# Transformer block: gated linear attention, spatial gating, adaptive norms, convolutional feed-forward network

A Trainium2 kernel in Tile, and a series of changes to it. Each change is traced through the code, then its result is given.

The kernel runs one backbone block over 512 tokens of width 1024. Weights stream from DRAM through `raw` tiles, and `stream_split` cuts each block into a high part `wh` (ScalarE) and a low part `wl` (VectorE), from which three matmuls form one product. The five gate projections and the down projection use a seven-product block scheme: sums of weight quarters are built in DRAM by accumulating GpSimd DMAs in `sums_build`, or added in SBUF, while `hx_sum` builds the matching activation sums for the gates that read `hx`. `weights()` paces building, splitting and loading by spec index. Tile orders instructions by their tile accesses and slots, and `in_order`, `behind_last` and `behind_pe` add ordering edges of their own.

## The inputs

The reference program's inputs, by name, type and shape:

~~~text
x: float32 [1, 512, 1024]
c: float32 [1, 1024]
ctx: float32 [1, 256, 1024]
c_ctx: float32 [1024]
w_ada: float32 [1, 1024, 6144]
b_ada: float32 [1, 6144]
norm1_g: float32 [1, 1024]
norm2_g: float32 [1, 1024]
w_in: float32 [1, 1024, 7200]
sgu_ln_g: float32 [1, 1024]
sgu_ln_b: float32 [1, 1024]
sgu_w: float32 [1, 8, 128, 128]
sgu_b: float32 [1, 8, 128]
gla_w2: float32 [1, 2, 16, 512]
gla_b2: float32 [1, 2, 512]
gla_norm_g: float32 [1, 1024]
w_br_a: float32 [1, 1024, 1024]
w_br_b: float32 [1, 1024, 1024]
w_o: float32 [1, 1024, 1024]
ffn_w_up: float32 [1, 1024, 5632]
ffn_conv_w: float32 [1, 3, 3, 2816]
ffn_conv_b: float32 [1, 2816]
ffn_w_down: float32 [1, 2816, 1024]
final_norm_g: float32 [1024]
~~~

## The kernel

This version passes the check below. Parts that the changes do not touch are left out, as marked.

~~~python
from contextlib import ExitStack
import concourse.bass as bass
import concourse.tile as tile
from concourse import mybir
from concourse.masks import make_identity
from concourse._compat import with_exitstack
F32 = mybir.dt.float32
F32R = mybir.dt.float32r
BF16 = mybir.dt.bfloat16
U32 = mybir.dt.uint32
AF = mybir.ActivationFunctionType
ALU = mybir.AluOpType
AX = mybir.AxisListType
P = 128
D = 1024
S = 512
LC = 256
KT = 8
NH = 4
FF = 2816
FT = 22
GW = 64
EPS = 1e-6
O_U, O_VS, O_Q, O_R, O_GA, O_GB, O_K, O_V, O_LR = 0, 1024, 2048, 2560, 3584, 4608, 5632, 6144, 7168
HEAP = 43
LATE = 26
AHEAD = 4
HALF = (2, 2, 2, 2, 2, 1)
BLOCKS = len(HALF)
ENDS = 4
LEAD = 5
EARLY = 8
SUMS0 = 90
ADA2 = 7
DENSE = 10
SHSC = 6
WT = (1, 1)
RAW = 5
ADDED = 3
@with_exitstack
def backbone_kernel(
    stack: ExitStack,
    tc: tile.TileContext,
    x, c, ctx, c_ctx, w_ada, b_ada, norm1_g, norm2_g, w_in, sgu_ln_g, sgu_ln_b, sgu_w, sgu_b,
    gla_w2, gla_b2, gla_norm_g, w_br_a, w_br_b, w_o, ffn_w_up, ffn_conv_w, ffn_conv_b,
    ffn_w_down, final_norm_g, out,
):
    nc = tc.nc
    V, A, G, T = nc.vector, nc.scalar, nc.gpsimd, nc.tensor
    cp = stack.enter_context(tc.tile_pool(name="cp", bufs=1))
    wp = stack.enter_context(tc.tile_pool(name="wp", bufs=5))
    hp = stack.enter_context(tc.tile_pool(name="hp", bufs=HEAP))
    lp = stack.enter_context(tc.tile_pool(name="lp", bufs=LATE))
    sp = stack.enter_context(tc.tile_pool(name="sp", bufs=8))
    pm = stack.enter_context(tc.tile_pool(name="pm", bufs=4, space=bass.MemoryType.PSUM))
    pg = stack.enter_context(tc.tile_pool(name="pg", bufs=4, space=bass.MemoryType.PSUM))
    dp = stack.enter_context(tc.tile_pool(name="dp", bufs=1, space=bass.MemoryType.DRAM))
    cnt = [0]
    def nm(s):
        cnt[0] += 1
        return f"{s}_{cnt[0]}"
    def heap(shape, dt=F32, s="h"):
        return hp.tile(shape, dt, tag="h", name=nm(s))
    def late(shape, dt=F32, s="l"):
        return lp.tile(shape, dt, tag="l", name=nm(s))
    def small(n, s="s"):
        return sp.tile([P, n], F32, tag=f"sm{n}", name=nm(s))
    def mm():
        return pm.tile([P, 512], F32, tag="mm", name=nm("mm"))
    def gl():
        return pg.tile([P, 512], F32, tag="gl", name=nm("gl"))
    def const(shape, s, dt=F32):
        return cp.tile(shape, dt, tag=s, name=s)
    dma = nc.sync.dma_start
    def traced():
        return nc.cur_bb.bb.instructions
    def in_order(start, *engines):
        last = {}
        for i in traced()[start:]:
            e = i.engine
            if e in engines:
                if e in last:
                    tc.add_manual_dep(i, last[e], mybir.DependencyInfo(
                        mybir.DependencyClass.NoSync, mybir.DependencyReason.DATA), reason="in_order")
                last[e] = i.name
    def behind_pe(f, engine):
        after = next(z for z in reversed(traced()) if z.engine == T.engine)
        start = len(traced())
        f()
        for i in traced()[start:]:
            if i.engine == engine.engine:
                tc.add_manual_dep(i, after.name, mybir.DependencyInfo(
                    mybir.DependencyClass.Sync, mybir.DependencyReason.SCHED_ONLY), reason="behind_pe")
    ident = const([P, P], "ident")
    make_identity(nc, ident)
    ones = const([P, P], "ones")
    G.memset(ones, 1.0)
    maskf = const([P, P], "maskf")
    G.affine_select(out=maskf, in_=ones, pattern=[[1, P]], base=0, channel_multiplier=-1,
                    compare_op=ALU.is_ge, fill=0.0)
    maskb = const([P, P], "maskb")
    G.affine_select(out=maskb, in_=ones, pattern=[[-1, P]], base=0, channel_multiplier=1,
                    compare_op=ALU.is_ge, fill=0.0)
    eps_t = const([P, 1], "eps_t")
    G.memset(eps_t, EPS)
    one_t = const([P, 1], "one_t")
    G.memset(one_t, 1.0)
    masks = (maskf.bitcast(U32), maskb.bitcast(U32))
    r8 = lambda ap: ap.rearrange("(a p) -> a p", p=P)
    adma = nc.scalar.dma_start
    A.preload_act_table_set("natural_log_exp_and_others")
    rows_a = late([72, P], s="rows")
    for o, ap in ((0, c[0]), (8, c_ctx), (16, norm1_g[0]), (24, b_ada[0])):
        adma(rows_a[o:o + ap.shape[0] // P, :], r8(ap))
    def tok_load(ap, n, pool):
        tiles = []
        for t in range(n):
            pair = [pool([P, 512], s="xin") for _ in range(2)]
            for hf in range(2):
                dma(pair[hf], ap[t * P:(t + 1) * P, hf * 512:(hf + 1) * 512])
            tiles.append(pair)
        return tiles
    START = len(traced())
    xin = tok_load(x[0], 4, heap)
    specs = []
    def w_cols(w, c0, n=P, k0=0, kn=KT):
        specs.append((w[k0 * P:(k0 + kn) * P, c0:c0 + n].rearrange("(k p) c -> p k c", p=P), kn, n, 0))
    wi = w_in[0]
    for h in range(1, NH):
# ... lines 130 to 136 left out
    R_AT = len(specs)
    for w_ in (w_br_b, w_o):
        for hf in range(2):
            for k in range(KT // 2):
                w_cols(w_[0], hf * 512, 512, 2 * k, 2)
    for f in range(FT):
        w_cols(ffn_w_up[0], f * P)
        w_cols(ffn_w_up[0], FF + f * P)
    def quarters(w, c0):
        return lambda b, row, col: w[(4 * b + 2 * row) * P:(4 * b + 2 * row + 2) * P,
                                     c0 + col * 512:c0 + (col + 1) * 512]
    def sum_tiles(blocks):
        return [[dp.tile([2 * P, 576], F32, name=nm("sum"))[:, :512] for _ in range(4)] for _ in range(blocks)]
    def w_block(ap, kn=2, back=0):
        specs.append((ap.rearrange("(k p) c -> p k c", p=P), kn, 512, back))
    def quarter(b, row, col):
        r0 = (4 * b + HALF[b] * row) * P
        return ffn_w_down[0][r0:r0 + HALF[b] * P, col * 512:(col + 1) * 512]
    sums = [[dp.tile([n * P, 576], F32, name=nm("sum"))[:, :512] for _ in range(4)] for n in HALF]
    gate_weights = [(quarters(wi, c0), sum_tiles(2)) for c0 in (O_R, O_VS, O_GA, O_GB)]
    gate_weights.append((quarters(w_br_a[0], 0), sum_tiles(2)))
    down_specs, specs = specs, []
    for g, (g_quarter, g_sums) in enumerate(gate_weights):
        for n, f in enumerate((lambda b: g_quarter(b, 0, 0),
                               lambda b: g_quarter(b, 0, 1) if g < ADDED else g_sums[b][0], lambda b: g_sums[b][1],
                               lambda b: g_quarter(b, 1, 0), lambda b: g_sums[b][3], lambda b: g_quarter(b, 1, 1),
                               lambda b: g_sums[b][2])):
            for b in range(2):
                w_block(f(b), back=2 if n == 1 and g < ADDED else 0)
    down_specs[R_AT:R_AT] = specs
    specs = down_specs
    by_block = lambda f, b0=0, b1=BLOCKS: [w_block(f(b), HALF[b]) for b in range(b0, b1)]
    by_block(lambda b: quarter(b, 0, 0))
    by_block(lambda b: sums[b][0])
    by_block(lambda b: sums[b][1])
    by_block(lambda b: quarter(b, 1, 0))
    by_block(lambda b: sums[b][3])
    by_block(lambda b: quarter(b, 1, 1), 0, BLOCKS - ENDS)
    by_block(lambda b: sums[b][2])
    by_block(lambda b: quarter(b, 1, 1), BLOCKS - ENDS)
    def sums_build(quarter, sums, added=False):
        for step in ((((1, (0, 0)), (2, (1, 0)), (3, (0, 1))), ((3, (1, 1)),), ((1, 3),), ((2, 1),)) if added else
                     (((0, (0, 1)), (1, (1, 1)), (2, (1, 0)), (3, (0, 1))), ((0, (0, 0)), (3, (1, 1))),
                      ((1, 0),), ((2, 1),))):
            for b in range(len(sums)):
                for dst, src in step:
                    ap = quarter(b, *src) if isinstance(src, tuple) else sums[b][src]
                    if len(step) > 2:
                        behind_pe(lambda: G.dma_start(sums[b][dst], ap), G)
                    else:
                        behind_pe(lambda: G.dma_start(sums[b][dst], ap, accum_op=ALU.add), G)
                    yield
    def gate_sums():
        for g, z in enumerate(gate_weights):
            yield from sums_build(*z, g < ADDED)
    building = [(SUMS0, sums_build(quarter, sums)), (1, gate_sums())]
    raws, splits, olds = {}, {}, {}
    pos = [0, 0, 0]
    def stream_load(upto):
        while pos[0] < min(upto, len(specs)):
            i = pos[0]
            ap, kn, n, _ = specs[i]
            raw = wp.tile([P, max(kn, 1024 // n), n], F32, tag="raw", name=nm("raw"), bufs=RAW)[:, :kn]
            dma(raw, ap)
            raws[i] = raw
            pos[0] += 1
    def stream_split(upto):
        while pos[1] < min(upto, len(specs)):
            i = pos[1]
            stream_load(i + 1)
            _, kn, n, back = specs[i]
            raw = raws.pop(i)
            if back:
                behind_last(lambda: V.tensor_tensor(raw, raw, olds.pop(i - back), op=ALU.add), V)
            olds[i] = raw
            wh = wp.tile([P, max(kn, 1024 // n), n], F32R, tag="wh", name=nm("wh"))[:, :kn]
            wl = wp.tile([P, max(kn, 1024 // n), n], F32R, tag="wl", name=nm("wl"))[:, :kn]
            A.copy(wh, raw)
            V.tensor_tensor(wl, raw, wh.bitcast(F32), op=ALU.subtract)
            splits[i] = (wh, wl)
            pos[1] += 1
    def split_parts():
        i = pos[1]
        stream_load(i + 1)
        _, kn, n, _ = specs[i]
        raw = raws.pop(i)
        wh = wp.tile([P, max(kn, 1024 // n), n], F32R, tag="wh", name=nm("wh"))[:, :kn]
        wl = wp.tile([P, max(kn, 1024 // n), n], F32R, tag="wl", name=nm("wl"))[:, :kn]
        A.copy(wh, raw)
        splits[i] = (wh, wl)
        pos[1] += 1
        return lambda: V.tensor_tensor(wl, raw, wh.bitcast(F32), op=ALU.subtract)
    def gate_pace(i):
        return i % 3 if i > 45 else i % 4 == 0
    def weights():
        i = pos[2]
        pos[2] += 1
        for at, steps_ in building:
            for _ in range((i >= at and (at > 1 or i < R_AT or gate_pace(i))) + (at <= i < DENSE)):
                next(steps_, None)
        stream_split(i + 2)
        stream_load(i + 1 + AHEAD)
        return splits.pop(i)
    GROUPS = (1, 1, 1, 1, 2, 2)
    NG = len(GROUPS)
    G0 = [sum(GROUPS[:i]) for i in range(NG)]
    fv = [tuple(wp.tile([P, 2, 512], dt, tag=tag, name=nm(tag), **kw)
                for tag, dt, kw in (("raw", F32, dict(bufs=RAW)), ("wh", F32R, {}), ("wl", F32R, {})))
          for _ in range(4)]
    fqk = []
# ... lines 247 to 251 left out
    def ada_load(g):
# ... lines 253 to 255 left out
        for kp in range(KT // nk):
            for kind in range(2):
                t_ = (heap if g in (3, 4) else late)([P, nk, cg], s="wa")
                c0 = kind * D + G0[g] * P
                dma(t_, w_ada[0, kp * nk * P:(kp + 1) * nk * P, c0:c0 + cg].rearrange("(k p) c -> p k c", p=P))
                wa.append(t_)
        return wa
    first_rows = lambda i, c0, n: wi[2 * i * P:(2 * i + 2) * P, c0:c0 + n].rearrange("(k p) c -> p k c", p=P)
    def v_load(i):
        dma(fv[i][0], first_rows(i, O_V, 512))
    def qk_tile():
        fqk.append((heap([P, 2, 2, P], s="qkraw"), late([P, 2, 2, P], F32R, s="qkh"),
                    late([P, 2, 2, P], F32R, s="qkl")))
    def qk_load(i):
        qk_tile()
        for j, c0 in enumerate((O_Q, O_K)):
            dma(fqk[i][0][:, j], first_rows(i, c0, P))
    def one_load(k):
        for j, c0 in enumerate((O_Q, O_K)):
            dma(fqk[k // 2][0][:, j, k % 2], wi[k * P:(k + 1) * P, c0:c0 + P])
        dma(fv[k // 2][0][:, k % 2], wi[k * P:(k + 1) * P, O_V:O_V + 512])
    def rest_load(after):
# ... lines 278 to 284 left out
        for i in traced()[start:]:
            if i.engine == G.engine:
                tc.add_manual_dep(i, after.name, mybir.DependencyInfo(
# ... lines 288 to 306 left out
    in_order(START, nc.sync.engine)
    def behind_last(f, *engines):
        ends = [max(i for i, z in enumerate(traced()) if z.engine == e.engine) for e in engines]
        f()
        for e, i in zip(engines, ends):
            in_order(i, e.engine)
# ... lines 313 to 321 left out
    def drain():
        while bg:
            tick()
    def split_act(src, n=512, s="a", lo_pool=heap, hi_pool=heap, eng=None):
        hi = hi_pool([P, n], F32R, s=s + "h")
        lo = lo_pool([P, n], F32R, s=s + "l")
        (eng or V.tensor_copy)(hi, src)
        V.tensor_tensor(lo, src, hi.bitcast(F32), op=ALU.subtract)
        return hi, lo
    def prod_k(ps, w, acts, k, c0, n):
        wh, wl = w
        ah, al = acts[k]
        for i, (a, b) in enumerate(((wh, ah), (wh, al), (wl, ah))):
            T.matmul(ps, a[:, k, :], b[:, c0:c0 + n], start=(k == 0 and i == 0), stop=(k == KT - 1 and i == 2))
    def prod_cm(ps, w, acts, c0=0, n=512):
        for k in range(KT):
            prod_k(ps, w, acts, k, c0, n)
# ... lines 339 to 345 left out
    def wide_step(ps, w, acts, t, k):
        wh, wl = w
        ah, al = acts[k]
        for i, (a, b) in enumerate(((ah, wh), (ah, wl), (al, wh))):
            T.matmul(ps, a[:, t * P:(t + 1) * P], b[:, k % 2, :], start=(k == 0 and i == 0),
                     stop=(k == KT - 1 and i == 2))
    def wide_tm(acts, done, step, at={}, strict=False):
        pss = [mm() for _ in range(4)]
        for k2 in range(KT // 2):
# ... lines 355 to 376 left out
    def rstd_of(ss, n, dim):
        r = small(n, "rstd")
        A.activation(r, ss, AF.Sqrt, bias=eps_t, scale=1.0 / dim)
        V.reciprocal(r, r)
        return r
    def columns(rows, n, name, bank=mm):
        ps = bank()
        T.transpose(ps[:, :n], rows, ident[:n, :n])
        cols_ = const([P, n], name)
        V.tensor_copy(cols_, ps[:, :n])
        return cols_
# ... lines 388 to 412 left out
    def norm_sq(pair, hf, ss):
        junk = heap([P, 512], BF16, s="junk")
        A.activation(junk, pair[hf], AF.Square, accum_out=ss[:, hf:hf + 1])
# ... lines 416 to 422 left out
    def rstd_b(v, r):
        t_ = small(1, "t")
        V.tensor_tensor(t_, r, r, op=ALU.mult)
        V.scalar_tensor_tensor(t_, t_, -0.5, v, op0=ALU.mult, op1=ALU.mult)
        V.scalar_tensor_tensor(r, t_, 1.5, r, op0=ALU.add, op1=ALU.mult)
    def norm_scale(pair, r, split=False):
        V.tensor_scalar(pair[0], pair[0], r, None, op0=ALU.mult)
        if split:
            A.mul(pair[1], pair[1], r)
        else:
            V.tensor_scalar(pair[1], pair[1], r, None, op0=ALU.mult)
# ... lines 434 to 450 left out
    STRICT = len(traced())
    xps = [(mm, gl)[k > 3]() for k in range(6)]
    def x_turn(ps, t, k):
        T.transpose(ps[:, t * P:(t + 1) * P], xin[t][k // 4][:, (k % 4) * P:(k % 4 + 1) * P], ident)
    fx = [None] + [heap([P, S], s="xT") for _ in range(KT - 1)]
    def x_out(k, ps, eng):
        eng(fx[k], ps)
    def x_turns(t):
# ... lines 459 to 475 left out
    def x_late(k):
        ps = gl()
        for t in range(4):
            x_turn(ps, t, k)
        x_out(k, ps, A.copy)
# ... lines 481 to 483 left out
    def first_hi(*tiles):
        for raw, wh, _ in tiles:
            A.copy(wh, raw)
    def first_lo(*tiles):
        for raw, wh, wl in tiles:
            V.tensor_tensor(wl, raw, wh.bitcast(F32), op=ALU.subtract)
    def one_hi(z, kk):
        raw, wh, _ = ((q[:, :, kk] if z in fqk else q[:, kk]) for q in z)
        A.copy(wh, raw)
    def one_lo(z, kk):
        raw, wh, wl = ((q[:, :, kk] if z in fqk else q[:, kk]) for q in z)
        V.tensor_tensor(wl, raw, wh.bitcast(F32), op=ALU.subtract)
    def first_split(i):
        for z in (fqk[i], fv[i]):
            first_hi(z)
            first_lo(z)
# ... lines 500 to 554 left out
    def ctx_mod(k2, ps):
# ... lines 556 to 565 left out
        V.tensor_tensor(lo, f, hi.bitcast(F32), op=ALU.subtract)
    def lr_stack(dst, ps):
        V.tensor_copy(dst, ps)
        V.tensor_tensor(dst[64:96, :], ps[64:96, :], dst[64:96, :].bitcast(F32), op=ALU.subtract)
    def lr_part(ps, f, k0):
        for k in range(k0, k0 + 4):
            j = 32 * (k % 4)
            T.matmul(ps[j:j + 32, :], w_lr[:, k, :], f[k], start=(k < 4), stop=(k >= 4), tile_position=(0, j))
    def lr_out(dst, sb, sel, n):
        ps = gl()
        for z, part in enumerate(sb):
            T.matmul(ps[:96, :n], sel.rearrange("p a b -> p (a b)"), part, start=(z == 0), stop=(z == len(sb) - 1))
        lr_stack(dst, ps[:96, :n])
    QS = float(P) ** -0.5
# ... lines 580 to 599 left out
    def v_out(t, ps):
        pairs = [heads[h]["v"][t] for h in range(2)]
        for h, (hi, _) in enumerate(pairs):
            A.copy(hi, ps[:, h * 256:(h + 1) * 256])
        for h, (hi, lo) in enumerate(pairs):
            V.tensor_tensor(lo, ps[:, h * 256:(h + 1) * 256], hi.bitcast(F32), op=ALU.subtract)
    def split_ps(hi, lo, ps):
        A.copy(hi, ps)
        V.tensor_tensor(lo, ps, hi.bitcast(F32), op=ALU.subtract)
    heads = [dict() for _ in range(NH)]
    o_tok = []
    def v_tiles(h):
        v = [[late([P, 2, 256], F32R, s=s_) for _ in range(2)] for s_ in ("vx", "vx", "vc")]
        heads[h]["v"] = [[z[:, t % 2, :] for z in v[t // 2]] for t in range(6)]
    w2s = []
    def w2_stack():
        for raw in w2r:
            st = late([96, 512], F32R, s="w2s")
            V.tensor_copy(st, raw)
            V.tensor_tensor(st[32:64, :], raw[32:64, :], st[32:64, :].bitcast(F32), op=ALU.subtract)
            w2s.append(st)
# ... lines 621 to 631 left out
    AT = {1: 1, 2: 0, 3: 1, 4: 0}
# ... lines 633 to 696 left out
    for k in range(KT):
        d = dp.tile([P, S], F32, name=nm("fx"))
# ... lines 699 to 711 left out
    def gate_col(h):
        return ([b2[:, d * 4 + h:d * 4 + h + 1] for d in range(2)],
                [w2s[d][:, h * P:(h + 1) * P] for d in range(2)])
    def step_zc(h):
        S_ = heads[h]
# ... lines 717 to 743 left out
    def step_zx(h):
        S_ = heads[h]
# ... lines 746 to 787 left out
    def step_decay(h):
        S_ = heads[h]
# ... lines 790 to 799 left out
    def mm3(ps, a, b, start, stop):
        for z, (p_, q_) in enumerate(((a[0], b[0]), (a[0], b[1]), (a[1], b[0]))):
            T.matmul(ps, p_, q_, start=(start and z == 0), stop=(stop and z == 2))
# ... lines 803 to 809 left out
    def step_transpose(h):
        S_ = heads[h]
# ... lines 812 to 827 left out
    def step_scores(h):
        S_ = heads[h]
# ... lines 830 to 836 left out
        V.tensor_tensor(pt.rearrange("p (i t) -> p i t", i=4), pmask[0], pmask[1], op=ALU.add)
        S_["pt"] = split_act(pt, s="pt", lo_pool=late, hi_pool=late, eng=A.copy)
        S_["qs"] = [split_act(z.rearrange("p i t -> p (i t)"), s="q", lo_pool=late, hi_pool=late, eng=A.copy) for z in S_["q"]]
    def split_st(pair, raw):
        A.copy(pair[0], raw)
        V.tensor_tensor(pair[1], raw, pair[0].bitcast(F32), op=ALU.subtract)
    def step_s0(h):
        S_ = heads[h]
# ... lines 845 to 857 left out
    def step_u(h, n0, n1):
        S_ = heads[h]
        for n in range(n0, n1):
            for d in range(2):
# ... lines 862 to 865 left out
                V.tensor_tensor(raw, u[:, :256], S_["raw", d], op=ALU.add)
                V.tensor_scalar(raw, raw, S_["dec"][d][:, i:i + 1], None, op0=ALU.mult)
                S_["raw", d] = raw
                split_st(S_["st"][d][j], raw)
    def step_o(h, part):
        S_ = heads[h]
        for i in ((1, 2), (0, 3))[part]:
            po = gl()
            oc = po[:, :256]
            for d in range(2):
                mm3(oc, [z[:, i * P:(i + 1) * P] for z in S_["qs"][d]], S_["st"][d][i], d == 0, False)
            mm3(oc, [z[:, i * P:(i + 1) * P] for z in S_["pt"]], S_["v"][i],
                False, True)
            V.tensor_copy(S_["o"][i // 2][:, i % 2, :], oc)
            junk = late([P, 256], BF16, s="junk")
            A.activation(junk, oc, AF.Square, accum_out=oss[:, h, i:i + 1])
        if part == 1:
            S_.clear()
    hooks = []
    hooked = [0]
    def hook():
        hooked[0] += 1
        if (hooked[0] % 2 or pos[2] >= 8) and pos[2] < R_AT:
            next(building[1][1], None)
        if hooks:
            f = hooks.pop(0)
            f[0](*f[1:])
    kcs = {}
    def ctx_k(h, part):
        ps = mm()
        for k in range(KT):
            wh, wl = part(k)
            ah, al = hc[k]
            for i, (a, b) in enumerate(((wh, ah), (wh, al), (wl, ah))):
                T.matmul(ps[:, :LC], a, b, start=(k == 0 and i == 0), stop=(k == KT - 1 and i == 2))
        kcs[h] = heap([P, LC], s="kc")
        A.copy(kcs[h], ps[:, :LC])
        hook()
    def o_tiles(h):
        heads[h]["o"] = [(late if h < 2 else heap)([P, 2, 256], s="o") for _ in range(2)]
        o_tok.append(heads[h]["o"])
    def x_unit(store, h):
# ... lines 908 to 910 left out
        store[h] = heap([P, S], s="kq")
        if store is qxs:
            A.mul(store[h], ps, QS)
        else:
# ... lines 915 to 917 left out
    def v_units():
        ws = [weights() for _ in range(KT // 2)]
        v = []
        for t in range(6):
            ps = mm()
            for k in range(KT):
                wide_step(ps, ws[k // 2], hx if t < 4 else hc, t % 4, k)
            v.append(split_act(ps, s="v", lo_pool=late if t < 3 else heap, hi_pool=late, eng=A.copy))
            for h in (2, 3):
                heads[h].setdefault("v", []).append([z[:, (h - 2) * 256:(h - 1) * 256] for z in v[t]])
            hook()
            hook()
    def steps(h):
        if h + 1 < NH:
            rest = [(step_u, h, 0, 3), (step_z, h + 1), (lambda: None,)]
        else:
            rest = [(step_u, h, n, n + 1) for n in range(3)]
        return [(step_transpose, h), (step_scores, h), (step_s0, h)] + rest + [(step_o, h, 0), (step_o, h, 1)]
    list(step_zx(0))
    for t in range(2):
        ps = mm()
        for k in range(KT):
            wh, wl = fv[k // 2][1:]
            ah, al = hc[k]
            for i, (a, b) in enumerate(((ah, wh), (ah, wl), (al, wh))):
                T.matmul(ps, a[:, t * P:(t + 1) * P], b[:, k % 2, :], start=(k == 0 and i == 0),
                         stop=(k == KT - 1 and i == 2))
            if k % (2 if t else 4) == (1 if t else 3):
                next(building[1][1])
        v_out(4 + t, ps)
        if t == 0:
# ... lines 949 to 955 left out
    def k1_part(k):
        if k == 4:
            list(step_zc(0))
        return [z[:, k, :] for z in k1]
# ... lines 960 to 974 left out
    hooks += steps(3)
    ones_r = const([P, P], "ones_r", F32R)
    V.tensor_copy(ones_r, ones)
    sw, swT, sgb = [], [], []
    def sgu_load(i):
        sw.append(late([P, 4, P], s="sw"))
        dma(sw[i], sgu_w[0, 4 * i:4 * i + 4].rearrange("g p q -> p g q"))
        sgb.append(heap([P, 4, P], s="sgb"))
        dma(sgb[i], sgu_b[0:1, 4 * i:4 * i + 4, :].rearrange("o g p -> o (g p)").to_broadcast([P, 512]))
    def sgu_turn(i):
        ps = gl()
        for g in range(4):
            T.transpose(ps[:, g * P:(g + 1) * P], sw[i][:, g, :], ident)
        swT.append(heap([P, 4, P], s="swT"))
        V.tensor_copy(swT[i], ps)
        sgu_hl.append(split_act(swT[i].rearrange("p g q -> p (g q)"), s="sw", lo_pool=late, hi_pool=late, eng=A.copy))
    sgu_hl = []
    def sgu_bias(i):
        ps = gl()
        for z, w_ in enumerate(sgu_hl[i]):
            T.matmul(ps, ones_r, w_, start=(z == 0), stop=(z == 1))
        for g in range(4):
            V.scalar_tensor_tensor(sgb[i][:, g, :], ps[:, g * P:(g + 1) * P],
                                   lnb[:, 4 * i + g:4 * i + g + 1], sgb[i][:, g, :], op0=ALU.mult, op1=ALU.add)
    bc_g = {}
    cols = {}
    def ada2(*kinds, ahead=ADA2):
        todo = [(kind, j) for kind in kinds for j in range(2)]
        at = lambda kind, j: 2048 + ("g1", "sh", "sc", "g2").index(kind) * 1024 + j * 512
        acc = []
        for kind, j in todo:
            a_ = late([P, 512], s="acc")
            A.mul(a_.rearrange("p (b r) -> p b r", b=4), ident.unsqueeze(1).to_broadcast([P, 4, P]), 0.0)
            c0 = at(kind, j)
            dma(a_[0:1, :], b_ada[0:1, c0:c0 + 512])
            acc.append(a_)
        coming, steps_ = [], [(k, i) for k in range(KT) for i in range(len(todo))]
        for n in range(len(steps_) + ahead):
            if n < len(steps_):
                k, i = steps_[n]
                c0 = at(*todo[i])
                w_ = late([P, 512], s="wa2")
                dma(w_, w_ada[0, k * P:(k + 1) * P, c0:c0 + 512])
                coming.append(w_)
            if n >= ahead:
                k, i = steps_[n - ahead]
                behind_last(lambda: V.scalar_tensor_tensor(acc[i], coming.pop(0), cs[:, k, 0:1], acc[i],
                                                           op0=ALU.mult, op1=ALU.add), V)
            yield
        pairs = []
        for a_ in acc:
            pairs.append(split_act(a_, s="acc", eng=A.copy))
            yield
        yield
        yield
        for (ah, al), (kind, j) in zip(pairs, todo):
            ps = gl()
            T.matmul(ps, ones_r, ah, start=True, stop=False)
            T.matmul(ps, ones_r, al, start=False, stop=True)
            if kind in ("g1", "g2"):
                t_ = late([P, 512], s=kind)
                A.copy(t_, ps)
                bc_g[kind, j] = t_
            else:
                t_ = heap([P, 4, P], s="dg")
                V.tensor_tensor(t_, ps.rearrange("p (b r) -> p b r", b=4),
                                ident.unsqueeze(1).to_broadcast([P, 4, P]), op=ALU.mult)
                if kind not in cols:
                    cols[kind] = const([P, 8], "col_" + kind)
                V.reduce_sum(cols[kind][:, j * 4:j * 4 + 4], t_, axis=AX.X)
            yield
    a_kept, ob_kept = {}, {}
    def spill(src, start=G.dma_start):
        d = dp.tile([P, S], F32, name=nm("kept"))
        start(d, src)
        return d
    ugs, spills = [], []
    def sgu_part(j):
        ug = ugs[j]
        ps = gl()
        for t in range(4):
            T.matmul(ps[:, t * P:(t + 1) * P], vraw[j // 4][t][:, (j % 4) * P:(j % 4 + 1) * P], swT[j // 4][:, j % 4, :], start=True, stop=True)
        s_ = heap([P, 4, P], s="sg")
        V.scalar_tensor_tensor(s_, ps.rearrange("p (t r) -> p t r", t=4), lng[:, j:j + 1],
# ... lines 1059 to 1062 left out
    def hx_sum(b):
        def quad(i, hf):
            t_ = heap([P, 2, 256], s="fq")
            for kk in range(2):
                dma(t_[:, kk], fx_kept[4 * b + 2 * i + kk][:, hf * 256:(hf + 1) * 256])
            return t_
        def kept(name, t_, p, q, op):
            V.tensor_tensor(t_, p, q, op=op)
            pair = [pool([P, 2, 256], F32R, s="xs") for pool in (heap, late)]
            A.copy(pair[0], t_)
            V.tensor_tensor(pair[1], t_, pair[0].bitcast(F32), op=ALU.subtract)
            hx_sums[name, b] = pair
        a21, a22, a11 = quad(0, 1), quad(1, 1), quad(0, 0)
        yield
        kept("p1", a22, a21, a22, ALU.subtract)
        yield
        kept("s2", a22, a22, a11, ALU.subtract)
        a12 = quad(1, 0)
        yield
        kept("s3", a21, a11, a21, ALU.subtract)
        yield
        V.tensor_tensor(a12, a12, a22, op=ALU.add)
        for kk in range(2):
            hi, lo = (z[:, 256:512] for z in hx[4 * b + kk])
            A.copy(hi, a12[:, kk])
            V.tensor_tensor(lo, a12[:, kk], hi.bitcast(F32), op=ALU.subtract)
        yield
    sums_of = [hx_sum(0), hx_sum(1)]
    def piece(tied=True):
        if tied:
            behind_pe(lambda: [next(z) for z in sums_of], V)
        else:
            for z in sums_of:
                next(z)
    ups = []
    piece(False)
    def u_out():
        ug = heap([P, S], s="ug")
        A.activation(ug, ups.pop(0), AF.Gelu)
        ugs.append(ug)
    for j in range(KT):
        w = weights()
        ups.append(mm())
        for k in range(KT):
            prod_k(ups[-1], w, hx, k, 0, S)
            if k == 3:
                hook()
                for _ in range((0, 0, 1, 1, 1, 2, 1, 1)[j]):
                    u_out()
        hook()
        if j in (5, 6):
            piece()
    u_out()
    while hooks:
        hook()
    piece()
    ob_t = {}
    def of_sums(found):
        return lambda name: ([lambda kk, t, z=z: z[:, kk, t * P:(t + 1) * P] for z in found(name, b)] for b in range(2))
    def r_quad(name):
        i, hf = int(name[1]) - 1, int(name[2]) - 1
        for b in range(2):
            yield [lambda kk, t, b=b, z=z: hx[4 * b + 2 * i + kk][z][:, (2 * hf + t) * P:(2 * hf + t + 1) * P]
                   for z in range(2)]
    x_sum = of_sums(lambda name, b: hx_sums[name, b])
    def r_sum(name):
        return r_quad("a12") if name == "q4" else x_sum(name)
    def r_silu(src):
        z = late([P, 512], s="obt")
        A.activation(z, src, AF.Silu)
        return z
# ... lines 1134 to 1148 left out
    def taken(ps, pool=late):
        t_ = pool([P, 512], s="dt")
        A.copy(t_, ps)
        return t_
    def combine(a, b, op, pool=late):
        t_ = pool([P, 512], s="dc")
        V.tensor_tensor(t_, a, b, op=op)
        return t_
    def gate_product(banks, ops, first=False):
        zs = []
        for a in ops:
            zs.append((weights(), a))
            tick(ticks.pop(0))
        for t in range(2):
            for b, ((wh, wl), (hi, lo)) in enumerate(zs):
                for kk in range(2):
                    for i, (a, w) in enumerate(((hi, wh), (hi, wl), (lo, wh))):
                        T.matmul(banks[t], a(kk, t), w[:, kk, :], start=(first and b == 0 and kk == 0 and i == 0),
                                 stop=(b == 1 and kk == 1 and i == 2), skip_group_check=True)
    banks = []
    def gate(out, pool, at={}, mids=late, quad=r_quad, sum_=r_sum, pool1=None):
        pool1 = pool1 or pool
        fresh = not banks
        banks.extend([bank() for _ in range(2)] for bank in (mm, gl, mm) if fresh)
        X, Z, Y = banks
        banks.reverse()
        later = lambda i: at.get(i, lambda: None)()
        gate_product(X, quad("a11"), True)
        if fresh:
            m1 = [taken(z, mids) for z in X]
        else:
            for t in range(2):
                A.copy(Y[t], X[t])
        later(0)
        gate_product(Z, sum_("p1"), True)
        m5 = [taken(z, mids) for z in Z]
        later(1)
        gate_product(X, sum_("s2"))
        u2 = [taken(z, mids) for z in X]
        later(2)
        gate_product(Y, quad("a21"), fresh)
        for t in range(2):
            out(0, t, combine(Y[t], m1[t], ALU.add, pool) if fresh else Y[t])
        later(3)
        gate_product(X, sum_("s3"))
        for t in range(2):
            out(1, t + 2, combine(m5[t], X[t], ALU.subtract, pool1))
        later(4)
        gate_product(Z, sum_("q4"))
        for t in range(2):
            out(1, t, combine(Z[t], u2[t], ALU.subtract, pool1))
        later(5)
        gate_product(X, quad("a22"))
        later(6)
        for t in range(2):
            out(0, t + 2, X[t])
    orv = const([P, 4, 4], "orv")
    V.tensor_scalar(orv, oss, 1.0 / 256, None, op0=ALU.mult)
    A.activation(orv, orv, AF.Sqrt, bias=eps_t, scale=1.0)
    V.reciprocal(orv, orv)
    ors = orv
    pending = []
    def r_out(hf, t, src):
        z = r_silu(src)
        if (hf, t) in ((0, 0), (0, 1), (1, 2), (1, 3)):
            r_gate(hf, t, z)
        else:
            pending.append((hf, t, z))
    def r_step(i):
        if i == 2:
            piece()
        if i in (3, 5):
            sgu_load(i // 2 - 1)
    bg += [ada2("g1", ahead=5), ada2("sh", "sc", ahead=SHSC)]
    ticks = [0] * 4 + [1, 0] * 5 + [1, 0] * 7 + [0, 0] + [1] * 12 + [0, 1] * 7 + [1, 1, 2] * 5
    gate(r_out, heap, {i: lambda i=i: r_step(i) for i in range(7)}, heap)
    vraw = [[None] * 4 for _ in range(2)]
    stats = const([P, 4, 2, 6], "stats")
    def vs_out(hf, t, src):
        z = vraw[hf][t] = heap([P, 512], s="vr") if not hf else src
        A.activation(z, src, AF.Gelu)
        V.bn_stats(stats[:, t, hf, :], z)
    def vs_step(i):
        if i < 4:
            r_gate(*pending.pop(2 if i < 2 else 0))
        if i in (1, 2):
            sgu_turn(i - 1)
# ... lines 1236 to 1239 left out
    SGU_ORDER = (4, 5, 6, 7, 0, 1, 2, 3)
    gate(vs_out, heap, {i: lambda i=i: vs_step(i) for i in range(7)}, late, pool1=late)
    mv = const([P, 4, 2], "mv")
    for t in range(4):
        V.bn_aggr(mv[:, t, :], stats[:, t, :, :])
    var = const([P, 4], "var")
    A.activation(var, mv[:, :, 1], AF.Sqrt, bias=eps_t, scale=1.0)
    V.reciprocal(var, var)
# ... lines 1248 to 1251 left out
    def sgu_step(i):
        while spills:
            j, ug = spills.pop(0)
            a_kept[j] = spill(ug, adma)
        for n in ((), (0, 1), (2, 3), (4, 5), (6, 7), (), ())[i]:
            sgu_part(SGU_ORDER[n])
    def squash(dst, name):
        def out(hf, t, src):
            z = src if hf else heap([P, 512], s=name)
            A.activation(z, src, AF.Sigmoid)
            dst[hf, t] = z
        return out
    def restore(d, acts, s_):
        t_ = heap([P, S], s=s_)
        dma(t_, d)
        return lambda: acts.append(split_act(t_, s=s_, eng=A.copy))
    def restores(kept_, s_):
        acts, behind_ = [], []
        def step():
            n = len(acts) + len(behind_)
            if n < KT:
                behind_.append(restore(kept_[n], acts, s_))
            if len(behind_) > (2 if n < KT else 0):
                behind_.pop(0)()
        return acts, step
    sga, sgb_t = {}, {}
    def ga_step(i):
        if i < 2:
            ob_turn(i + 6)
        sgu_step(i)
    gate(squash(sga, "sga"), heap, {i: lambda i=i: ga_step(i) for i in range(7)}, late)
    found = {}
    def a_prep():
        tiles = {}
        for i, hf in ((0, 0), (0, 1), (1, 1), (1, 0)):
# ... lines 1287 to 1291 left out
            yield
        def kept(name, b, src):
            hi, lo = heap([P, 2, 256], F32R, s="ah"), late([P, 2, 256], F32R, s="al")
            A.copy(hi, src)
            V.tensor_tensor(lo, src, hi.bitcast(F32), op=ALU.subtract)
            found[name, b] = hi, lo
# ... lines 1298 to 1318 left out
    def a_step(n):
        behind_last(lambda: [next(a_steps, None) for _ in range(n)], V)
    ob, ob_step = restores(ob_kept, "ob")
    def gb_step(i):
        a_step((4, 2, 2, 2, 2, 2, 2)[i])
    gate(squash(sgb_t, "sgb"), heap, {i: lambda i=i: gb_step(i) for i in range(7)})
    def bra_out(hf, t, src):
        V.tensor_tensor(sga[hf, t], src, sga[hf, t], op=ALU.mult)
    def bra_step(i):
        a_step((2, 0, 0, 0, 0, 0, 0)[i])
        if i > 2:
            ob_step()
# ... lines 1331 to 1333 left out
    def mg_turn(j):
        ps = gl()
        for t in range(4):
            T.transpose(ps[:, t * P:(t + 1) * P], sgb_t[j // 4, t][:, (j % 4) * P:(j % 4 + 1) * P], ident)
        mg.append(split_act(ps, s="mg", lo_pool=late, eng=A.copy))
    def brb_done(hf, t, ps):
        z = sgb_t[hf, t]
        V.tensor_tensor(z, ps, z, op=ALU.mult)
        V.tensor_tensor(z, z, sga[hf, t], op=ALU.add)
    def brb_step():
        ob_step()
        tick((1 + (len(ob) >= 8)))
    wide_tm(ob, brb_done, brb_step, {(2 + j // 2, 4 * (j % 2)): lambda j=j: mg_turn(j) for j in range(4)})
    am2 = const([P, 8], "am2")
    def ada2_end():
        drain()
        V.tensor_scalar(am2, cols["sc"], 1.0, None, op0=ALU.add)
        V.tensor_tensor(am2, am2, n2g, op=ALU.mult)
# ... lines 1352 to 1365 left out
    def crow_turn(i):
        ps = gl()
        T.transpose(ps[:, :110], crow[i], ident[:110, :110])
        V.tensor_copy(ccol[:, i * 110:(i + 1) * 110], ps[:, :110])
# ... lines 1370 to 1372 left out
    def norm2_root(t):
        s_ = small(1, "n2s")
        V.reduce_sum(s_, ss2[:, t, :], axis=AX.X)
        return rstd_of(s_, 1, D)
    def norm2_scale(t, r):
        xs = [heap([P, 512], s="xs") for _ in range(2)]
        V.tensor_scalar(xs[0], x1[t][0], r, None, op0=ALU.mult)
        A.mul(xs[1], x1[t][1], r)
        xs_t.append(xs)
# ... lines 1382 to 1403 left out
    def wo_add(hf, t, ps):
        tmp = late([P, 512], s="yt")
        V.tensor_tensor(tmp, ps, bc_g["g1", hf], op=ALU.mult)
        V.tensor_tensor(x1[t][hf], x1[t][hf], tmp, op=ALU.add)
        return lambda: A.activation(tmp, x1[t][hf], AF.Square, accum_out=ss2[:, t, hf:hf + 1])
    N2 = []
    def turn_first():
        N2.append(len(traced()))
        N2.append(norm2_turn(0))
        for k2 in range(2):
            norm2_out(0, k2, N2[1][k2], A.copy)
# ... lines 1415 to 1477 left out
    def tile_op(a, b, op):
        t_ = heap(list(a.shape), s="ds")
        V.tensor_tensor(t_, a, b, op=op)
        return t_
    kept = {}
    def quads(b):
        (a11, a21), (a12, a22) = gpair[2 * b:2 * b + 2]
        return a11, a12, a21, a22
# ... lines 1486 to 1503 left out
        def last(b):
            V.tensor_tensor(kept[b], quads(b)[1], kept[b], op=ALU.add)
            return act_both(kept[b])
# ... lines 1507 to 1519 left out
    EARLY_AT = {3: 1, 7: 2, 11: 3, 15: 4, 18: 5, 20: 7, 21: EARLY}
# ... lines 1521 to 1545 left out
    def out_step(pv, hf, t, c0, n, part):
        tmp, xv = out_add(pv, hf, t, c0, n)
        A.activation(tmp, xv, AF.Square, accum_out=ss3[:, t, part:part + 1])
# ... lines 1549 to 1560 left out
        def finish():
            A.mul(xg[t], xg[t], r)
            adma(out[0, t * P:(t + 1) * P, 0:512], xg[t])
            V.scalar_tensor_tensor(x1[t][1], x1[t][1], r, fng[1], op0=ALU.mult, op1=ALU.mult)
            dma(out[0, t * P:(t + 1) * P, 512:1024], x1[t][1])
        return finish
    n, todo = [0], []
    def product_in(ps, t, z, first, last):
        (wh, wl), (ah, al) = z
        n_ = ah.shape[1]
# ... lines 1571 to 1575 left out
    def operands():
# ... lines 1577 to 1580 left out
        return z
    def products(banks, first=True, stop=False, blocks=BLOCKS):
        for b in range(blocks):
            z = operands()
# ... lines 1585 to 1588 left out
    def combine(a, b, op):
        t_ = late([P, 512], s="dc")
        V.tensor_tensor(t_, a, b, op=op)
        return t_
    def taken(ps):
        t_ = late([P, 512], s="dt")
        A.copy(t_, ps)
        return t_
    def left(t, src):
        out_step(src, 0, t, 0, 512, 0)
        xg.append(late([P, 512], s="xg"))
        V.tensor_tensor(xg[t], x1[t][0], fng[0], op=ALU.mult)
    X, Z = [gl() for _ in range(2)], [gl() for _ in range(2)]
    Y = [mm() for _ in range(2)]
# ... lines 1603 to 1632 left out
        def part():
            out_step(Z[t], 1, t, 0, 512, 1)
            while ends:
                ends.pop()()
        ends.append(out_tok(t, part, 1))
    ends.pop()()
_INS = ['x', 'c', 'ctx', 'c_ctx', 'w_ada', 'b_ada', 'norm1_g', 'norm2_g', 'w_in', 'sgu_ln_g', 'sgu_ln_b', 'sgu_w',
        'sgu_b', 'gla_w2', 'gla_b2', 'gla_norm_g', 'w_br_a', 'w_br_b', 'w_o', 'ffn_w_up', 'ffn_conv_w', 'ffn_conv_b',
        'ffn_w_down', 'final_norm_g']
_OUTS = [((1, 512, 1024), 'float32')]
def kernel(**inputs):
# ... lines 1644 to 1650 left out
    for name in _INS:
        a = _np.ascontiguousarray(inputs[name])
        arrays[f"in_{name}_dram"] = a
        args.append(nc.dram_tensor(f"in_{name}_dram", a.shape, _mybir.dt.from_np(a.dtype), kind="ExternalInput").ap())
    for i, (shape, dtype) in enumerate(_OUTS):
        dt = _mybir.dt.from_np(_np.dtype(dtype))
        args.append(nc.dram_tensor(f"out_{i}_dram", shape, dt, kind="ExternalOutput").ap())
# ... lines 1658 to 1663 left out
~~~

## The check

Each version is built for the chip and then run in the instruction-level simulator with its race detector on. The run must end, and the outputs must be finite and agree with the reference within bounds. A version can fail by a data race (a PSUM bank conflict among them), a semaphore race, a deadlock, NaN or inf, wrong values, a read of memory that it has not written, or a refusal by the build. The simulator fills memory that was never written with NaN and refuses most reads of bytes that still belong to an earlier tile. Tile gives a tile its slot at its first write; tiles of one tag take their slots in the order in which the code first writes them, while other ready work may be reordered; a deadlock over slots is found when the kernel is built.

## Change 1, to the kernel above

~~~diff
--- before.py
+++ after.py
@@ -36,7 +36,7 @@
 SHSC = 6
 WT = (1, 1)
 RAW = 5
-ADDED = 3
+HERE = (0,0,0,2,0)
 @with_exitstack
 def backbone_kernel(
     stack: ExitStack,
@@ -147,8 +147,8 @@
                                      c0 + col * 512:c0 + (col + 1) * 512]
     def sum_tiles(blocks):
         return [[dp.tile([2 * P, 576], F32, name=nm("sum"))[:, :512] for _ in range(4)] for _ in range(blocks)]
-    def w_block(ap, kn=2, back=0):
-        specs.append((ap.rearrange("(k p) c -> p k c", p=P), kn, 512, back))
+    def w_block(ap, kn=2, how=None):
+        specs.append((ap.rearrange("(k p) c -> p k c", p=P), kn, 512, how))
     def quarter(b, row, col):
         r0 = (4 * b + HALF[b] * row) * P
         return ffn_w_down[0][r0:r0 + HALF[b] * P, col * 512:(col + 1) * 512]
@@ -157,12 +157,22 @@
     gate_weights.append((quarters(w_br_a[0], 0), sum_tiles(2)))
     down_specs, specs = specs, []
     for g, (g_quarter, g_sums) in enumerate(gate_weights):
-        for n, f in enumerate((lambda b: g_quarter(b, 0, 0),
-                               lambda b: g_quarter(b, 0, 1) if g < ADDED else g_sums[b][0], lambda b: g_sums[b][1],
-                               lambda b: g_quarter(b, 1, 0), lambda b: g_sums[b][3], lambda b: g_quarter(b, 1, 1),
-                               lambda b: g_sums[b][2])):
+        for n in range(7):
             for b in range(2):
-                w_block(f(b), back=2 if n == 1 and g < ADDED else 0)
+                key = g, b
+                quad = {0: (0, 0), 3: (1, 0), 5: (1, 1)}.get(n)
+                how = None
+                if HERE[g]:
+                    if n < 2:
+                        quad, how = (0, n), ("add" if n else "start", key)
+                    elif HERE[g] > 1 and n == 2:
+                        quad, how = (1, 1), ("add", key)
+                    elif HERE[g] > 1 and n == 3:
+                        how = "feed", key
+                    elif HERE[g] > 1 and n == 6:
+                        specs.append((None, 2, 512, ("kept", key)))
+                        continue
+                w_block(g_quarter(b, *quad) if quad else g_sums[b][{1: 0, 2: 1, 4: 3, 6: 2}[n]], how=how)
     down_specs[R_AT:R_AT] = specs
     specs = down_specs
     by_block = lambda f, b0=0, b1=BLOCKS: [w_block(f(b), HALF[b]) for b in range(b0, b1)]
@@ -174,45 +184,55 @@
     by_block(lambda b: quarter(b, 1, 1), 0, BLOCKS - ENDS)
     by_block(lambda b: sums[b][2])
     by_block(lambda b: quarter(b, 1, 1), BLOCKS - ENDS)
-    def sums_build(quarter, sums, added=False):
-        for step in ((((1, (0, 0)), (2, (1, 0)), (3, (0, 1))), ((3, (1, 1)),), ((1, 3),), ((2, 1),)) if added else
-                     (((0, (0, 1)), (1, (1, 1)), (2, (1, 0)), (3, (0, 1))), ((0, (0, 0)), (3, (1, 1))),
-                      ((1, 0),), ((2, 1),))):
+    CHAINS = ((((0, (0, 1)), (1, (1, 1)), (2, (1, 0)), (3, (0, 1))), ((0, (0, 0)), (3, (1, 1))), ((1, 0),), ((2, 1),)),
+              (((1, (0, 0)), (2, (1, 0)), (3, (0, 1))), ((3, (1, 1)),), ((1, 3),), ((2, 1),)),
+              (((3, (0, 1)),), ((3, (1, 1)),)))
+    def sums_build(quarter, sums, here=0):
+        for n, step in enumerate(CHAINS[here]):
             for b in range(len(sums)):
                 for dst, src in step:
                     ap = quarter(b, *src) if isinstance(src, tuple) else sums[b][src]
-                    if len(step) > 2:
+                    if not n:
                         behind_pe(lambda: G.dma_start(sums[b][dst], ap), G)
                     else:
                         behind_pe(lambda: G.dma_start(sums[b][dst], ap, accum_op=ALU.add), G)
                     yield
     def gate_sums():
         for g, z in enumerate(gate_weights):
-            yield from sums_build(*z, g < ADDED)
+            yield from sums_build(*z, HERE[g])
     building = [(SUMS0, sums_build(quarter, sums)), (1, gate_sums())]
-    raws, splits, olds = {}, {}, {}
+    raws, splits, chains = {}, {}, {}
     pos = [0, 0, 0]
     def stream_load(upto):
         while pos[0] < min(upto, len(specs)):
             i = pos[0]
             ap, kn, n, _ = specs[i]
-            raw = wp.tile([P, max(kn, 1024 // n), n], F32, tag="raw", name=nm("raw"), bufs=RAW)[:, :kn]
-            dma(raw, ap)
-            raws[i] = raw
+            if ap is not None:
+                raw = wp.tile([P, max(kn, 1024 // n), n], F32, tag="raw", name=nm("raw"), bufs=RAW)[:, :kn]
+                dma(raw, ap)
+                raws[i] = raw
             pos[0] += 1
     def stream_split(upto):
         while pos[1] < min(upto, len(specs)):
             i = pos[1]
             stream_load(i + 1)
-            _, kn, n, back = specs[i]
-            raw = raws.pop(i)
-            if back:
-                behind_last(lambda: V.tensor_tensor(raw, raw, olds.pop(i - back), op=ALU.add), V)
-            olds[i] = raw
+            _, kn, n, how = specs[i]
+            raw = raws.pop(i, None)
+            kind, key = how or (None, None)
+            if kind == "start":
+                chains[key] = raw
+            elif kind == "add":
+                old = chains[key]
+                behind_last(lambda: V.tensor_tensor(old, old, raw, op=ALU.add), V)
+                raw = old
+            elif kind == "kept":
+                raw = chains.pop(key)
             wh = wp.tile([P, max(kn, 1024 // n), n], F32R, tag="wh", name=nm("wh"))[:, :kn]
             wl = wp.tile([P, max(kn, 1024 // n), n], F32R, tag="wl", name=nm("wl"))[:, :kn]
             A.copy(wh, raw)
             V.tensor_tensor(wl, raw, wh.bitcast(F32), op=ALU.subtract)
+            if kind == "feed":
+                behind_last(lambda: V.tensor_tensor(chains[key], chains[key], raw, op=ALU.add), V)
             splits[i] = (wh, wl)
             pos[1] += 1
     def split_parts():
~~~

The change replaces ADDED with HERE, so gates 0 to 2 take all their sums from DRAM while gate 3 accumulates three sums in its `raw` tiles through `chains`. Two things are to be checked: whether the two `raw` slots held until "kept" leave enough of RAW for the loads ahead, and whether `gate_sums` traces every write of `g_sums` before the `stream_load` that reads it.

`weights()` number i calls `stream_split(i + 2)` and then `stream_load(i + 1 + AHEAD)`. When spec i+4 loads, three loaded blocks are unsplit, i+2 to i+4. Gate 3's two "start" tiles sit beside them: 2 + 3 = 5 = `RAW`. An "add" or "feed" block is last read in its own turn of `stream_split`, and "kept" loads nothing, so every slot taken is released by instructions written earlier.

`gate_sums` yields 16 times per CHAINS[0] gate and 4 times for gate 3. Before the gates come the six bare `next` calls. `v_units` and the u loop take 12 specs, so calls 1 to 11 give 11 yields plus 9 under `DENSE`. Their 12 and 14 hooks in front of `R_AT` give at least 6 and 7. That is 39; gates 0 and 1 need 32. Gate 2 needs yields 41 to 48 over calls `R_AT`+26 to `R_AT`+37, where one call in four alone would add at least 6 to 9. Above 45, `i % 3` averages one per call and delivers the other 20 ahead of their loads. `if not n:` keeps each first write plain.

Verdict: it passes the check.

Result: the version passed the check.

## Change 2, on top of change 1

~~~diff
--- before.py
+++ after.py
@@ -36,7 +36,7 @@
 SHSC = 6
 WT = (1, 1)
 RAW = 5
-HERE = (0,0,0,2,0)
+HERE = (2,3,1,4,0)
 @with_exitstack
 def backbone_kernel(
     stack: ExitStack,
@@ -162,16 +162,17 @@
                 key = g, b
                 quad = {0: (0, 0), 3: (1, 0), 5: (1, 1)}.get(n)
                 how = None
-                if HERE[g]:
-                    if n < 2:
-                        quad, how = (0, n), ("add" if n else "start", key)
-                    elif HERE[g] > 1 and n == 2:
+                if n < 2 and HERE[g] in (1, 2, 3):
+                    quad, how = (0, n), ("add" if n else "start", key)
+                if n == 2 and HERE[g] > 1:
+                    how = "start", key
+                    if HERE[g] == 2:
                         quad, how = (1, 1), ("add", key)
-                    elif HERE[g] > 1 and n == 3:
-                        how = "feed", key
-                    elif HERE[g] > 1 and n == 6:
-                        specs.append((None, 2, 512, ("kept", key)))
-                        continue
+                if n == 3 and HERE[g] > 1:
+                    how = "feed", key
+                if n == 6 and HERE[g] > 1:
+                    specs.append((None, 2, 512, ("kept", key)))
+                    continue
                 w_block(g_quarter(b, *quad) if quad else g_sums[b][{1: 0, 2: 1, 4: 3, 6: 2}[n]], how=how)
     down_specs[R_AT:R_AT] = specs
     specs = down_specs
@@ -186,7 +187,9 @@
     by_block(lambda b: quarter(b, 1, 1), BLOCKS - ENDS)
     CHAINS = ((((0, (0, 1)), (1, (1, 1)), (2, (1, 0)), (3, (0, 1))), ((0, (0, 0)), (3, (1, 1))), ((1, 0),), ((2, 1),)),
               (((1, (0, 0)), (2, (1, 0)), (3, (0, 1))), ((3, (1, 1)),), ((1, 3),), ((2, 1),)),
-              (((3, (0, 1)),), ((3, (1, 1)),)))
+              (((3, (0, 1)),), ((3, (1, 1)),)),
+              (((1, (0, 0)), (3, (0, 1))), ((3, (1, 1)),), ((1, 3),)),
+              (((0, (0, 1)), (1, (1, 1)), (3, (0, 1))), ((0, (0, 0)), (3, (1, 1))), ((1, 0),)))
     def sums_build(quarter, sums, here=0):
         for n, step in enumerate(CHAINS[here]):
             for b in range(len(sums)):
@@ -231,8 +234,6 @@
             wl = wp.tile([P, max(kn, 1024 // n), n], F32R, tag="wl", name=nm("wl"))[:, :kn]
             A.copy(wh, raw)
             V.tensor_tensor(wl, raw, wh.bitcast(F32), op=ALU.subtract)
-            if kind == "feed":
-                behind_last(lambda: V.tensor_tensor(chains[key], chains[key], raw, op=ALU.add), V)
             splits[i] = (wh, wl)
             pos[1] += 1
     def split_parts():
@@ -896,7 +897,7 @@
                 mm3(oc, [z[:, i * P:(i + 1) * P] for z in S_["qs"][d]], S_["st"][d][i], d == 0, False)
             mm3(oc, [z[:, i * P:(i + 1) * P] for z in S_["pt"]], S_["v"][i],
                 False, True)
-            V.tensor_copy(S_["o"][i // 2][:, i % 2, :], oc)
+            (A.copy if h == 1 else V.tensor_copy)(S_["o"][i // 2][:, i % 2, :], oc)
             junk = late([P, 256], BF16, s="junk")
             A.activation(junk, oc, AF.Square, accum_out=oss[:, h, i:i + 1])
         if part == 1:
@@ -1240,7 +1241,7 @@
         if i in (3, 5):
             sgu_load(i // 2 - 1)
     bg += [ada2("g1", ahead=5), ada2("sh", "sc", ahead=SHSC)]
-    ticks = [0] * 4 + [1, 0] * 5 + [1, 0] * 7 + [0, 0] + [1] * 12 + [0, 1] * 7 + [1, 1, 2] * 5
+    ticks = [1, 0] * 14 + [0, 0] + [1] * 12 + [0, 1] * 7 + [1] * 14
     gate(r_out, heap, {i: lambda i=i: r_step(i) for i in range(7)}, heap)
     vraw = [[None] * 4 for _ in range(2)]
     stats = const([P, 4, 2, 6], "stats")
~~~

The change sets HERE to (2,3,1,4,0) with two more CHAINS variants, deletes the "feed" add in `stream_split`, moves one head's copy to ScalarE and rewrites `ticks`. Two things are to be checked: whether `ticks` has an entry for every pop in `gate_product` and advances `ada2` in time, and whether `chains[key]` contains quarter (1, 0) when the "kept" spec splits it.

`ticks` has 28 + 2 + 12 + 14 + 14 = 70 entries. `gate_product` pops two per call, `gate` calls it seven times, and `gate_weights` lists five gates, which makes 70 pops. Whatever `bg` still holds is finished by `drain()` in `ada2_end` before `am2` reads `cols["sc"]`. The list holds.

The specs of gates 0, 1 and 3 (values 2, 3 and 4) end in `specs.append((None, 2, 512, ("kept", key)))`, so their seventh weight block is `chains[key]` itself. For gate 0 it starts as quarter (0, 0), and the two "add" blocks bring (0, 1) and (1, 1). For gates 1 and 3 it starts as `g_sums[b][1]`, the same three quarters. Quarter (1, 0) arrives with the "feed" spec at n = 3, but `stream_split` has no branch for that kind now: it splits the block and leaves the chain alone. CHAINS[2] to CHAINS[4] never write dst 2 either.

"kept" therefore splits a sum of three quarters where the scheme needs four. `gate_product(X, quad("a22"))` loses a22 times quarter (1, 0), and `out(0, t + 2, X[t])` hands wrong values to tokens 256 to 511.

Verdict: it gives wrong values.

Result: the version gave wrong values.

~~~text
output 0 (1, 512, 1024): relative error 2.140e-01 (under 2e-2 is asked for); farthest at (0, 256, 607): -0.5457049012184143 for 2.8822450637817383
~~~

## Change 3, on top of change 1

~~~diff
--- before.py
+++ after.py
@@ -36,7 +36,7 @@
 SHSC = 6
 WT = (1, 1)
 RAW = 5
-HERE = (0,0,0,2,0)
+HERE = (2,1,1,2,0)
 @with_exitstack
 def backbone_kernel(
     stack: ExitStack,
@@ -192,7 +192,7 @@
             for b in range(len(sums)):
                 for dst, src in step:
                     ap = quarter(b, *src) if isinstance(src, tuple) else sums[b][src]
-                    if not n:
+                    if len(step) > 2:
                         behind_pe(lambda: G.dma_start(sums[b][dst], ap), G)
                     else:
                         behind_pe(lambda: G.dma_start(sums[b][dst], ap, accum_op=ALU.add), G)
~~~

The change sets HERE to (2,1,1,2,0) and makes `sums_build` choose plain or accumulating DMA by `len(step) > 2` instead of by the step's index. Two things are to be checked: whether the first DMA into each `sums[b][dst]` is a plain write for every CHAINS entry in use, and whether RAW slots suffice while `chains` holds two `raw` tiles until "kept".

CHAINS[0] opens with a step of four pairs and CHAINS[1] with one of three, so `len(step) > 2` makes those first writes plain. Gates 0 and 3 now have the value 2 and use CHAINS[2], which is `(((3, (0, 1)),), ((3, (1, 1)),))`: both steps hold one pair. For them `len(step) > 2` is false from the beginning, and the first DMA into `sums[b][3]` carries `accum_op=ALU.add`.

An accumulating DMA reads its destination and then writes it, as the Trainium skill's page on DMA states. `sum_tiles` only allocates the block, and no line writes `g_sums[b][3]` earlier. Quarter (0, 1) is added to memory never written, NaN here, over all 256 × 512 elements. Gate 0 meets this first, because `gate_sums` takes the gates in order; gate 3 repeats it. On a chip the addend would be whatever DRAM held, so the block that n = 4 loads would be wrong there too.

The `raw` slots are not at fault: two held in `chains` plus three unsplit loads make five, equal to `RAW`.

Verdict: it produces NaN or inf.

Result: the version produced NaN or inf.

~~~text
NonfiniteError: sum_37_142 has 131072 nan elements, 100%
~~~

## Change 4, to the kernel above

~~~diff
--- before.py
+++ after.py
@@ -83,14 +83,6 @@
                     tc.add_manual_dep(i, last[e], mybir.DependencyInfo(
                         mybir.DependencyClass.NoSync, mybir.DependencyReason.DATA), reason="in_order")
                 last[e] = i.name
-    def behind_pe(f, engine):
-        after = next(z for z in reversed(traced()) if z.engine == T.engine)
-        start = len(traced())
-        f()
-        for i in traced()[start:]:
-            if i.engine == engine.engine:
-                tc.add_manual_dep(i, after.name, mybir.DependencyInfo(
-                    mybir.DependencyClass.Sync, mybir.DependencyReason.SCHED_ONLY), reason="behind_pe")
     ident = const([P, P], "ident")
     make_identity(nc, ident)
     ones = const([P, P], "ones")
@@ -181,10 +173,16 @@
             for b in range(len(sums)):
                 for dst, src in step:
                     ap = quarter(b, *src) if isinstance(src, tuple) else sums[b][src]
+                    after = next(z for z in reversed(traced()) if z.engine == T.engine)
+                    start = len(traced())
                     if len(step) > 2:
-                        behind_pe(lambda: G.dma_start(sums[b][dst], ap), G)
+                        G.dma_start(sums[b][dst], ap)
                     else:
-                        behind_pe(lambda: G.dma_start(sums[b][dst], ap, accum_op=ALU.add), G)
+                        G.dma_start(sums[b][dst], ap, accum_op=ALU.add)
+                    for i in traced()[start:]:
+                        if i.engine == G.engine:
+                            tc.add_manual_dep(i, after.name, mybir.DependencyInfo(
+                                mybir.DependencyClass.Sync, mybir.DependencyReason.SCHED_ONLY), reason="sums_build")
                     yield
     def gate_sums():
         for g, z in enumerate(gate_weights):
@@ -207,7 +205,7 @@
             _, kn, n, back = specs[i]
             raw = raws.pop(i)
             if back:
-                behind_last(lambda: V.tensor_tensor(raw, raw, olds.pop(i - back), op=ALU.add), V)
+                V.tensor_tensor(raw, raw, olds.pop(i - back), op=ALU.add)
             olds[i] = raw
             wh = wp.tile([P, max(kn, 1024 // n), n], F32R, tag="wh", name=nm("wh"))[:, :kn]
             wl = wp.tile([P, max(kn, 1024 // n), n], F32R, tag="wl", name=nm("wl"))[:, :kn]
@@ -1089,13 +1087,15 @@
         yield
     sums_of = [hx_sum(0), hx_sum(1)]
     def piece(tied=True):
+        after = next(z for z in reversed(traced()) if z.engine == T.engine)
+        start = len(traced())
+        for z in sums_of:
+            next(z)
         if tied:
-            behind_pe(lambda: [next(z) for z in sums_of], V)
-        else:
-            for z in sums_of:
-                next(z)
+            first = next(z for z in traced()[start:] if z.engine == V.engine)
+            tc.add_manual_dep(first, after.name, mybir.DependencyInfo(
+                mybir.DependencyClass.Sync, mybir.DependencyReason.SCHED_ONLY), reason="piece")
     ups = []
-    piece(False)
     def u_out():
         ug = heap([P, S], s="ug")
         A.activation(ug, ups.pop(0), AF.Gelu)
@@ -1110,7 +1110,9 @@
                 for _ in range((0, 0, 1, 1, 1, 2, 1, 1)[j]):
                     u_out()
         hook()
-        if j in (5, 6):
+        if j == 2:
+            piece(False)
+        if j == 7:
             piece()
     u_out()
     while hooks:
~~~

The change inlines `behind_pe` into `sums_build` and `piece`, drops `behind_last` from the `olds` add, and moves the `piece` calls around the `ups` loop. Two things are to be checked: whether the `olds` add stays correctly ordered against the other users of both `raw` tiles, and whether the `piece` calls advance `hx_sum` through each stage before `gate_product` reads its result.

`V.tensor_tensor(raw, raw, olds.pop(i - back), op=ALU.add)` reads two `raw` tiles and writes one. Tile's access tracking puts it behind both loads and in front of `A.copy(wh, raw)`, which is traced after it and reads the result. `behind_last` only added NoSync edges on VectorE, so the values do not depend on it.

`hx_sum` has five `yield` lines. Its segments load three quads, form "p1", form "s2" and load a12, form "s3", and last add the tile holding "s2" to a12 and write the split into columns 256 to 512 of `hx[4 * b + kk]`. `piece` is now called at j == 2, at j == 7, after `while hooks:`, and in `r_step` at i == 2: four calls. The kernel above makes five, which reach the last `yield`; a sixth `next(z)` would raise, so no further call is hidden.

"s3" is formed in time, but the fifth segment never runs. `r_sum("q4")` returns `r_quad("a12")`, which finds columns 256 to 512 of `hx[4 * b + kk]` as they were. Z accumulates the product of that operand, and `out(1, t, combine(Z[t], u2[t], ALU.subtract, pool1))` passes on wrong values.

Verdict: it gives wrong values.

Result: the version gave wrong values.

~~~text
output 0 (1, 512, 1024): relative error 3.517e-01 (under 2e-2 is asked for); farthest at (0, 171, 998): 1.7446986436843872 for -4.021753787994385
~~~

## Change 5, on top of change 1

~~~diff
--- before.py
+++ after.py
@@ -36,7 +36,7 @@
 SHSC = 6
 WT = (1, 1)
 RAW = 5
-HERE = (0,0,0,2,0)
+HERE = (2,1,1,2,0)
 @with_exitstack
 def backbone_kernel(
     stack: ExitStack,
~~~

The change sets HERE to (2,1,1,2,0), so gate 0 joins gate 3 in accumulating three sums in `raw` tiles and gates 1 and 2 accumulate one. Two things are to be checked: whether five `raw` slots suffice while `chains` holds two of them until "kept", and whether each `sums[b][dst]` still read from DRAM is written by its CHAINS entry before its load.

`weights()` number i splits specs through i+1 and then loads through i+4, so three loaded blocks wait unsplit. In gates 0 and 3 two "start" tiles stay in `chains` from n = 0 to the "kept" specs: 3 + 2 = 5 = `RAW`. "kept" specs load no `raw`, and in gates 1 and 2 the last access to a chain tile is the split of its "add" block, which frees it. Every slot a load takes is released by instructions written earlier.

Gates 0 and 3 read only dst 3 from DRAM, which CHAINS[2] writes; gates 1 and 2 read 1, 3 and 2, all in CHAINS[1]; gate 4 reads all four of CHAINS[0]. `if not n:` makes each first write plain. The yields are 4 + 12 + 12 + 4 = 32, then 16. Six bare `next` calls, 20 from `weights()` 1 to 11 and at least 7 u-loop hooks give 33 before the first gate. Gate 4's loads of sums begin at call `R_AT`+54 and need yields 41 to 48 by `R_AT`+65. One call in four alone adds at least 13 by the first and 16 by the last, giving 46 and 49, and above 45 `i % 3` adds more.

Verdict: it passes the check.

Result: the version passed the check.
